# A change to a kernel

A Trainium2 kernel in raw Bass. Each change is traced through the code before it is run; then its result is given, and at the end why.

## The inputs

From the reference program:

~~~python
D_MODEL = 1024
BATCH = 1
SEQ = 256
DEPTH = 2
CHUNK = 64
Q_BLOCK = 128
N_A_LAYERS = DEPTH // 2
N_B_LAYERS = DEPTH - N_A_LAYERS
DIFF_HEADS = 8
DIFF_HEAD_DIM = D_MODEL // (2 * DIFF_HEADS)
DIFF_V_DIM = 2 * DIFF_HEAD_DIM
SB_HEADS = 16
SB_HEAD_DIM = D_MODEL // SB_HEADS
PEER_HEADS = 8
PEER_N_KEYS = 128
PEER_N_EXPERTS = PEER_N_KEYS * PEER_N_KEYS
PEER_TOPK = 16
PEER_QUERY_DIM = 128
PEER_HALF = PEER_QUERY_DIM // 2
PEER_TOKEN_BLOCK = 128
ROPE_THETA = 10000.0
LN_EPS = 1e-5
RMS_EPS = 1e-5
DEEPNORM_ALPHA = (2.0 * DEPTH) ** 0.25
DEEPNORM_BETA = (8.0 * DEPTH) ** -0.25
DEPTH_2 = 4
N_MIXERS = 3
D_FF = 4 * D_MODEL
RMS_EPS_2 = 1e-6
N_BUCKETS = 32
MAX_DISTANCE = 128
N_BIAS_HEADS = 16
A_HEADS = 16
A_HEAD_DIM = 64
IDX_HEADS = 8
IDX_DIM = 64
TOPK_MAX = 256
A_IN = A_HEADS * A_HEAD_DIM + 2 * A_HEAD_DIM + IDX_HEADS * IDX_DIM + IDX_DIM + IDX_HEADS
B_HEADS = 16
B_KV_HEADS = 4
B_HEAD_DIM = 64
WINDOW = 128
B_IN = (B_HEADS + 2 * B_KV_HEADS) * B_HEAD_DIM
def setup_inputs(seed=0):
    out = dict(first_inputs(seed))
    for name, value in second_inputs(seed + 1).items():
        if name != "x":
            out[name + "_2"] = value
    return out
def setup_inputs(seed=0):
    import zlib
    import numpy as np
    out = dict(_drawn_inputs(seed))
    spreads = {}
    factors = {'a_q_gain_2': 8.0,
     'a_k_gain_2': 8.0,
     'b_q_gain_2': 8.0,
     'b_k_gain_2': 8.0,
     'c_q_a_gain_2': 8.0,
     'c_kv_a_gain_2': 8.0,
     'c_q_gain_2': 8.0,
     'c_k_gain_2': 8.0}
    for name, (base, spread) in spreads.items():
        noise = np.random.default_rng([zlib.crc32(name.encode()), seed]).standard_normal(out[name].shape)
        drawn = base * np.exp(spread * noise) if base else spread * noise
        out[name] = __import__('jax').numpy.asarray(drawn.astype(out[name].dtype))
    for name, factor in factors.items():
        out[name] = (out[name] * factor).astype(out[name].dtype)
    return out
~~~

## The kernel

This version passes the check below. Parts that the changes do not touch are left out, as marked.

~~~python
import itertools
import math
from contextlib import ExitStack
import numpy as np
import concourse.bass as bass
from concourse import mybir
F32 = mybir.dt.float32
F32R = mybir.dt.float32r
U32 = mybir.dt.uint32
I32 = mybir.dt.int32
ALU = mybir.AluOpType
ACT = mybir.ActivationFunctionType
AX = mybir.AxisListType
P = 128
T = 256
NT = T // P
D = 1024
KB = D // P
BANK = 512
SLOTS = 4
SLOT_COLS = 512
FF = 4 * D
FB = FF // P
HD = 64
HEADS = 16
DIFF_V = 128
PEER_HEADS, PEER_KEYS, TOPK, SEL = 8, 128, 16, 128
IDX_HEADS, K_SEL = 8, 64
KV_HEADS = 4
Q_RANK, KV_RANK, NOPE, ROPE, QK = 256, 128, 64, 32, 96
# ... lines 31 to 63 left out
ROUTE_AT = (1, 3, 4, 6)
ROPE_COLS = 2304
# ... lines 66 to 71 stand in the diff
STICK_TURN, PIECE_COLS = 8, 256
STICK_PIECES = (10, 11, 13, 14, 16, 17, 19, 20, 22, 23, 25, 26)
# ... lines 74 to 102 left out
def constants():
    c = np.zeros((P, CONST_WIDTH), np.float32)
    def put(name, value):
        at, width = CONST_COLS[name]
# ... lines 107 to 120 left out
    ang = np.arange(T, dtype=np.float32)[:, None] * inv[None, :]
# ... lines 122 to 140 left out
        before = self.total
# ... lines 142 to 145 left out
        self.bank, self.filled, self.freed, self.free = bank, filled, freed, freed - 1
class Chunk:
    def columns(self, k, at, w):
        return self.view[:, k, at:at + w]
class HalvedChunk(Chunk):
    def columns(self, k, at, w):
        if w == SLOT_COLS:
            return self.halves[:, :, k, :]
        return self.halves[:, at // PIECE_COLS, k, at % PIECE_COLS:at % PIECE_COLS + w]
def build(nc, A, out):
    es = ExitStack()
    with es:
# ... lines 158 to 211 left out
        sums = sb("sums", [P, 64])
# ... lines 213 to 219 left out
        ang = sb("ang", [P, NT, 4, ROPE])
        keysT = heads_arena[:, KB * T + D:KB * T + 2 * D].rearrange("p (h k) -> p h k", h=PEER_HEADS)
        scores = y[:, :, 0:2048]
        peer_qT = heads_arena[:, 0:D].rearrange("p (b t) -> p b t", t=P)
# ... lines 224 to 253 left out
        psum = [es.enter_context(nc.psum_tensor(f"psum{b}", [P, BANK], F32)) for b in range(8)]
        rel_bias = sb("rel_bias", [P, HEADS])
        neg_sink = sb("neg_sink", [P, HEADS])
# ... lines 257 to 263 left out
        def small_at(name):
            at, width = SMALL_COLS[name]
            return small[:, at:at + width]
# ... lines 267 to 275 left out
        psum_filled = [sem(f"psum_filled{b}") for b in range(8)]
        psum_freed = [sem(f"psum_freed{b}") for b in range(8)]
# ... lines 278 to 287 left out
        bias_read = sem("bias_read")
# ... lines 289 to 324 left out
        angle_ready = sem("angle_ready")
        sine_ready = sem("sine_ready")
# ... lines 327 to 347 left out
        def group(bank, times=1, fill=True):
            g = Group(bank, fills[bank] + 1, frees[bank] + 1)
            fills[bank] += times if fill else 0
            frees[bank] += times
            return g
# ... lines 353 to 445 left out
        class Piece:
# ... lines 447 to 454 left out
            def columns(self, k, at=0, w=PIECE_COLS):
                return self.view[:, k, at:at + w]
        class KeptPiece:
# ... lines 458 to 461 left out
            def columns(self, k, at=0, w=PIECE_COLS):
                return self.view[:, k, at:at + w]
        class PlacedPiece:
# ... lines 465 to 468 left out
            def columns(self, k, at=0, w=PIECE_COLS):
                return self.views[k // 4][:, k % 4, at:at + w]
# ... lines 471 to 474 left out
        def maps_turned(t, banks):
            parts = [([maps[t][:, b + j, 0, :] for j in range(4)], xT[:, b:b + 4, t * P:(t + 1) * P]) for b in (0, 4)]
            return Turn(parts, banks)
        def diff_turned(t, banks):
            qs = [([y[:, t, (b + j) * P:(b + j + 1) * P] for j in range(4)], diff_q[t][:, b:b + 4, :]) for b in (0, 4)]
            return Turn(qs + turn_tile(y[:, :, D:2 * D], diff_k, t), banks)
        class Second:
            def __init__(self):
# ... lines 483 to 488 stand in the diff
                for j in range(n):
# ... lines 490 to 495 stand in the diff
                self.o = [Piece(src, n, 2 + n % 2) for n, src in enumerate(column_pieces(A["w_o_a"][0], 0)[0:2])]
# ... lines 497 to 499 left out
                self.peer_q = [Piece(src, n, 2 + n % 2) for n, src in enumerate(column_pieces(A["peer_w_q"][0], 0)[0:2])]
                self.peer_q += [KeptPiece(peer_chunks[1], n, 2 + n) for n in range(2)]
                self.scores = [group(4 + b) for b in range(4)]
        class Stick:
            def __init__(self, t):
                self.t, self.norm, self.keys, banks = t, (2, t), 32, (2 * t, 2 * t + 1)
# ... lines 506 to 510 left out
                queries = column_pieces(A["w_q_b"][0], 0)
# ... lines 512 to 526 left out
            def heads(self, b):
# ... lines 528 to 585 left out
        diff_out_blocks = [(c, 0, n * SLOT_COLS, SLOT_COLS, 0, group(1 + n)) for n, c in enumerate(diff_out_chunks)]
        later_blocks[3] = diff_block(1, 3, 3)
        peer_turn = Turn(turn_tile(x, xT, 0), (4, 5))
# ... lines 589 to 600 stand in the diff
        for run in LN_RUNS:
            ln_root[run] = root_asked.plan()
            if run == (0, 0):
                diff_root.append(root_asked.plan())
# ... lines 605 to 608 left out
        kept_o = in_weights(A["w_o_b"][0], 0, 3, second.peer_q[3].group)
        mixed.append(plan_mixed(1))
        ln_in[EARLY_RUNS[0]] = plan_rows()
        stick = [Stick(0)]
        mixed.append(plan_mixed(2))
        ln_in[EARLY_RUNS[1]] = plan_rows()
        stick.append(Stick(1))
        mixed.append(plan_mixed(3))
        ln_in[EARLY_RUNS[2]] = plan_rows()
# ... lines 618 to 624 stand in the diff
        for slot, buffers in ((1, (6, 7)), (2, (0, 1))):
            picks = [n for n in range(WINDOWS * SEL) if n % GATHER_SLOTS in buffers]
# ... lines 627 to 633 left out
        for run, groups in ln_in.items():
# ... lines 635 to 771 left out
        def _(sp):
# ... lines 773 to 775 left out
            def load_chunks(chunks):
                for c in chunks:
                    if c.after:
                        sp.wait_ge(*c.after)
                    sp.dma_start(c.to, c.src).then_inc(c.sem, 16)
            def load_weights(p, first=0, last=None):
                load_chunks(p.chunks[first:last])
            def load_seam_chunk(c):
                sp.wait_ge(*c.after)
                for ks, loaded in ((slice(0, KB // 2), seam_half_loaded), (slice(KB // 2, KB), c.sem)):
                    sp.dma_start(c.to[:, ks, :], c.src[:, ks, :]).then_inc(loaded, 16)
# ... lines 787 to 797 left out
            def load_ln_rows():
                turned = gain_turn.last
                sp.wait_ge(psum_filled[turned.bank], turned.filled)
# ... lines 801 to 812 left out
            def load_keys(layer):
                sp.dma_start(keysT, A["peer_sub_keys"][layer]).then_inc(keys_loaded, 16)
# ... lines 815 to 832 left out
            for src, rows in ((A["norm_mix"], 4 * KB), (A["norm_mlp"], 4 * KB), (A["c_q_a_gain"], 2), (A["c_kv_a_gain"], 1)):
                sp.dma_start(norm_gains[gain_at:gain_at + rows, :],
                             src.rearrange("n (k p) -> (n k) p", p=P)).then_inc(bias_read, 16)
                gain_at += rows
            sp.dma_start(pos_i[:, :], A["positions"][0].rearrange("(t p) -> p t", p=P),
                         allow_slow_non_contiguous=True).then_inc(bias_read, 16)
            sp.dma_start(rel_bias[0:N_BUCKETS, :], A["rel_bias"]).then_inc(bias_read, 16)
# ... lines 840 to 843 left out
            load_chunks(diff_out_chunks[1:2])
            load_chunks(peer_chunks)
# ... lines 846 to 852 stand in the diff
            load_stick(second.o[0:2])
            load_stick(second.peer_q[0:2])
            scored = second.scores[3]
            sp.wait_ge(psum_filled[scored.bank], scored.filled)
            load_keys(1)
            for s in stick:
                load_stick(s.pieces[0:2])
                if s.t == 0:
                    load_chunks([kept_o])
                    for n in range(2):
                        used = second.o[2 + n].group
                        sp.wait_ge(psum_filled[used.bank], used.filled)
# ... lines 865 to 886 left out
            for t in range(NT):
                for half, g in enumerate(layers[-1].mlp.down[t]):
                    columns = slice(half * BANK, (half + 1) * BANK)
                    sp.wait_ge(psum_freed[g.bank], g.freed)
                    sp.dma_start(out[0, t * P:(t + 1) * P, columns], x[:, t, columns]).then_inc(stored, 16)
            sp.wait_ge(stored, 16 * 2 * NT)
        @block.tensor
        def _(pe):
            def bank_free(g):
                if g.free > 0:
                    pe.wait_ge(psum_freed[g.bank], g.free)
            def copied(g):
                pe.wait_ge(psum_freed[g.bank], g.freed)
            def turns(turn, first=0, last=None):
                for srcs, dst, g in turn.groups[first:last]:
# ... lines 902 to 906 left out
                    mm.then_inc(psum_filled[g.bank], 1)
            def project(blocks, block0=0, turned=None, source=xT, in_parts=False, second_half=None):
                slot_chunk = None
                for n, (c, c0, _, w, t, g) in enumerate(blocks):
# ... lines 911 to 918 left out
                    for k in range(c.rows):
# ... lines 920 to 923 left out
                        if n == 0 and turned and k % 4 == 0:
                            copied(turned[k // 4])
                        if in_parts and k % (KB // FIRST_PARTS) == 0:
                            pe.wait_ge(first_loaded[k * FIRST_PARTS // KB], 32)
# ... lines 928 to 941 stand in the diff
            def turn_prepared(turn, n):
# ... lines 943 to 945 left out
            def map_scores(g, t, h, nk):
                rows = slice(HD * (h % 2), HD * (h % 2) + HD)
                pe.matmul(psum[g.bank][:, 0:nk], diff_q[t][rows, h // 2, :], diff_k[rows, h // 2, 0:nk], start=True, stop=True)\
                    .then_inc(psum_filled[g.bank], 1)
            def attend(att, kind, first=0, last=NT * HEADS, turn=None):
                q, k, v = heads_of(kind)
                for i in range(first, last + 4):
                    if i < last:
                        h, t, nk = unit(i)
                        g = att.s[i]
                        if kind == "latent":
# ... lines 957 to 960 left out
                            pe.matmul(psum[g.bank][:, 0:nk], q(h, t), k(h, nk), start=True, stop=True)\
                                .then_inc(psum_filled[g.bank], 1)
# ... lines 963 to 965 left out
                        elif i % 2 == 0:
                            bank_free(g)
                            pe.matmul(psum[g.bank][:, 0:2 * nk], qT[:, h // 2, t * P:(t + 1) * P], paired_keys(kind, h, nk),
                                      start=True, stop=True).then_inc(psum_filled[g.bank], 1)
# ... lines 970 to 973 left out
                    if first <= i - 2 < last:
# ... lines 975 to 981 left out
                        mm.then_inc(psum_filled[g.bank], 1)
# ... lines 983 to 998 left out
            def turned_piece(c, t):
                to = piece_loaded_to(c)
# ... lines 1001 to 1004 left out
                mm.then_inc(psum_filled[c.group.bank], 1)
            def piece(c, t):
                to = piece_loaded_to(c)
                for k in range(KB):
                    mm = pe.matmul(to[:, 0:PIECE_COLS], xT[:, k, t * P:(t + 1) * P], c.columns(k), start=(k == 0), stop=(k == KB - 1))
                mm.then_inc(psum_filled[c.group.bank], 1)
            def stick_scores(s, b):
# ... lines 1012 to 1021 left out
                mm.then_inc(psum_filled[g.bank], 1)
            def stick_later(s, b):
# ... lines 1024 to 1033 left out
                mm.then_inc(psum_filled[g.bank], 1)
            def stick_values(s, b):
                heads, e = s.heads(b), stick_e[s.t][b % 2]
# ... lines 1037 to 1040 left out
                for n, h in enumerate(heads):
                    to = psum[g.bank][HD * (h % 2):HD * (h % 2) + HD, h // 2 % 4 * P:(h // 2 % 4 + 1) * P]
# ... lines 1043 to 1046 left out
            def stick_step(s, pair):
# ... lines 1048 to 1061 left out
                for j, first in enumerate(STICK_AT[t]):
                    both = (2 * j, 2 * j + 1)
# ... lines 1064 to 1075 left out
            def late_step(s, pair):
# ... lines 1077 to 1085 left out
                if QUERY_PIECES <= pair < QUERY_PIECES + 4:
                    if pair == QUERY_PIECES:
                        copied(s.peer_turn.last)
                    turned_piece(s.peer_q[pair - QUERY_PIECES], t)
                if pair == QUERY_SCORES:
                    pe.wait_ge(keys_loaded, s.keys)
                    for c in s.peer_q:
                        copied(c.group)
# ... lines 1094 to 1106 stand in the diff
                    turns(s.turn)
                for j, first in enumerate(SECOND_AT):
                    turned = s.turned[j]
                    if pair == first:
# ... lines 1111 to 1113 left out
                        for m, g in enumerate(s.s[j]):
                            bank_free(g)
                            map_scores(g, t, 2 * j + m, T)
                    if pair == first + 2:
# ... lines 1118 to 1123 left out
                        mm.then_inc(psum_filled[turned.bank], 1)
# ... lines 1125 to 1137 left out
                    turns(s.o_turn)
            def first_queries():
# ... lines 1140 to 1158 stand in the diff
            def rows_everywhere(run, n):
                g, row0 = ln_in[run][n], n // 2 * ROW_BLOCKS + run[0] * KB + n % 2 * 4
                pe.wait_ge(ln_rows_loaded, 32)
                bank_free(g)
# ... lines 1163 to 1165 left out
                mm.then_inc(psum_filled[g.bank], 1)
# ... lines 1167 to 1178 left out
            def early_input(l, pair):
                if pair == EARLY_TURN:
                    turn_normed(l.x_turn[0], l.normed0)
                if EARLY_CHUNK <= pair < EARLY_CHUNK + KB // 2:
                    c, c0, _, w, t, g = l.in0[0][0]
                    if pair == EARLY_CHUNK:
                        pe.wait_ge(weight_loaded[c.slot], c.loaded)
                        bank_free(g)
# ... lines 1187 to 1191 left out
                    if pair == EARLY_CHUNK + KB // 2 - 1:
                        mm.then_inc(psum_filled[g.bank], 1)
            def experts():
# ... lines 1195 to 1200 stand in the diff
                        else:
                            stick_step(stick[w - 1], pair)
                        if w < WINDOWS - 1:
                            late_step(late[w], pair)
                        if w > 0 and EARLY_ROWS <= pair < EARLY_ROWS + 4:
                            rows_everywhere(EARLY_RUNS[w - 1], pair - EARLY_ROWS)
                        if w < WINDOWS - 1 and LATE_ROWS <= pair < LATE_ROWS + 4:
                            rows_everywhere(late[w].norm, pair - LATE_ROWS)
# ... lines 1209 to 1215 left out
            def index_scores(index):
                t = index.t
                for h, g in enumerate(index.s):
                    half = slice(HD * (h % 2), HD * (h % 2) + HD)
                    bank_free(g)
                    pe.matmul(psum[g.bank][:, 0:(t + 1) * P], qT[half, KB + h // 2, t * P:(t + 1) * P],
                              kT[half, 1, 0:(t + 1) * P], start=True, stop=True).then_inc(psum_filled[g.bank], 1)
# ... lines 1223 to 1350 left out
            def attended_out(l, t):
                groups = l.att.v[t * HEADS // l.att.per:(t + 1) * HEADS // l.att.per]
# ... lines 1353 to 1388 left out
            pe.wait_ge(bias_read, 16 * 6)
            turns(gain_turn)
            bank_free(bias_row_group)
            pe.matmul(psum[bias_row_group.bank][0:HEADS, 0:384], rel_bias[0:N_BUCKETS, :],
                      const_at("bucket_of")[0:N_BUCKETS, :], start=True, stop=True)\
                .then_inc(psum_filled[bias_row_group.bank], 1)
# ... lines 1395 to 1412 left out
        def _(act):
            def filled(g):
                act.wait_ge(psum_filled[g.bank], g.filled)
            def turns(turn, scales=None, first=0, last=None):
                for n, (srcs, dst, g) in enumerate(turn.groups[first:last]):
# ... lines 1418 to 1420 left out
                    act.activation(dst, src, ACT.Copy, scale=scales[n] if scales else 1.0).then_inc(psum_freed[g.bank], 1)
            def outputs(blocks, to):
                for _, _, at, w, t, g in blocks:
                    filled(g)
                    act.activation(to(t, at, w), psum[g.bank][:, 0:w], ACT.Copy).then_inc(psum_freed[g.bank], 1)
# ... lines 1426 to 1430 left out
            def exps(att, sink0=None, first=0, last=NT * HEADS):
                for u in range(first, last):
                    h, t, nk = unit(u)
                    act.wait_ge(psum_freed[att.s[u].bank], att.s[u].freed)
                    if u >= 3:
                        act.wait_ge(psum_filled[att.t[u - 3].bank], att.t[u - 3].filled)
# ... lines 1437 to 1444 left out
            def then(ins):
                steps[0] += 1
                ins.then_inc(act_step, 1)
                return steps[0]
# ... lines 1449 to 1470 left out
            def stick_outputs(s, half):
                act.wait_ge(unit_done.sem, s.done0 + (half + 1) * s.n // 2)
                g = s.out[half]
                act.activation(stick_oT[s.t][:, 4 * half:4 * half + 4, :], psum[g.bank][:, :].rearrange("p (b t) -> p b t", t=P),
                               ACT.Copy).then_inc(psum_freed[g.bank], 1)
            def stick_piece(s, n, kind):
# ... lines 1477 to 1480 left out
                if kind == 0:
                    last = act.activation(stick_kT[:, 2 * n:2 * n + 2, t * P:(t + 1) * P], pairs, ACT.Copy)
                elif kind == 1:
                    for r in range(2):
                        rows = slice(HD * r, HD * r + HD)
                        last = act.activation(stick_q[t][rows, 2 * n:2 * n + 2, r, :], pairs[rows, :, :], ACT.Copy, scale=HD ** -0.5)
# ... lines 1487 to 1496 stand in the diff
                t = s.t
# ... lines 1498 to 1501 left out
                for j, first in enumerate(STICK_AT[t]):
                    both = (2 * j, 2 * j + 1)
                    if pair == first + 1:
                        exps_done[0] = stick_exps_of_scores(s, both)
# ... lines 1506 to 1511 left out
            def late_step(s, pair):
# ... lines 1513 to 1516 left out
                if QUERY_PIECES < pair <= QUERY_PIECES + 4:
# ... lines 1518 to 1520 left out
                    act.activation(peer_qT[:, 2 * n:2 * n + 2, :], psum[g.bank][:, 0:PIECE_COLS].rearrange("p (b t) -> p b t", t=P),
                                   ACT.Copy).then_inc(psum_freed[g.bank], 1)
# ... lines 1523 to 1540 left out
            def gate(w, h):
                e = slice(h * TOPK, (h + 1) * TOPK)
                act.wait_ge(gate_asked.sem, w * PEER_HEADS + h + 1)
# ... lines 1544 to 1558 left out
            def last_pick(n):
                k = n % SEL
                act.wait_ge(dotted.sem, n + 1)
                act.activation(gelu[:, k:k + 1], dots[:, k:k + 1], ACT.Gelu).then_inc(gelu_given.sem, 1)
# ... lines 1563 to 1586 stand in the diff
                    squares(0, y[:, 0, D:2 * D])
                if pair == EARLY_ROOT_IN + 1:
# ... lines 1589 to 1591 left out
            def experts():
                for w in range(WINDOWS):
                    for pair in range(PAIRS_IN_TILE):
# ... lines 1595 to 1598 left out
                        if w == WINDOWS - 1 and pair >= EARLY_SQUARES:
                            early_input(layers[0], pair)
# ... lines 1601 to 1609 stand in the diff
                            gate(w, h + 2)
# ... lines 1611 to 1614 left out
            def squares(t, to):
                act.activation(to, x[:, t, :], ACT.Square, accum_out=sums[:, t:t + 1])\
# ... lines 1617 to 1625 left out
            def high_part(m, q, i=0):
# ... lines 1627 to 1632 left out
                act.activation(split_piece[n][0][:, :], raw_piece[n], ACT.Copy).then_inc(high_ready.sem, 1)
            def split_input(l, t):
                for j, (_, dst, g) in enumerate(l.mlp_turn[t].groups):
                    act.wait_ge(psum_freed[g.bank], g.freed)
                    act.activation(split_x[0][:, 4 * j:4 * j + 4, t * P:(t + 1) * P], dst, ACT.Copy).then_inc(x_high.sem, 1)
            def mlp(l):
                m = l.mlp
                def hidden_high_part(n, i=0):
# ... lines 1641 to 1643 left out
                    for b, g in enumerate(m.up[n]):
                        act.activation(hidden[:, n % 2, b * T:(b + 1) * T], psum[g.bank][:, T:2 * T], ACT.Copy).then_inc(hidden_copied.sem, 1)
# ... lines 1646 to 1664 left out
            def keys_apart(part, t, at, pairs):
# ... lines 1666 to 1668 left out
                heads = psum[g.bank][:, 0:P * pairs].rearrange("p (b t) -> p b t", t=P)
                to = kT[:, at:at + 2 * pairs, here].rearrange("p (b r) t -> p b r t", r=2)
# ... lines 1671 to 1736 left out
            def latent(l):
# ... lines 1738 to 1746 left out
                def keys(t, first=0, last=None):
                    for _, _, at, w, _, g in l.kv_blocks[t][first:last]:
# ... lines 1749 to 1753 left out
                        act.activation(k96[:, t, h * QK:(h + n) * QK].rearrange("p (h d) -> p h d", d=QK)[:, :, 0:NOPE],
                                       src[:, :, 0:NOPE], ACT.Copy).then_inc(psum_freed[g.bank], 1)
# ... lines 1756 to 1815 left out
        def _(dve):
            steps = [0]
            def then(ins):
                steps[0] += 1
                ins.then_inc(dve_step, 1)
                dve.wait_ge(dve_step, steps[0])
# ... lines 1822 to 1827 left out
            def filled(g):
                dve.wait_ge(psum_filled[g.bank], g.filled)
            def copied(g):
                dve.wait_ge(psum_freed[g.bank], g.freed)
# ... lines 1832 to 1861 left out
            def attend(att, kind, mask0=None, sink0=None, first=0, last=NT * HEADS, between=None):
                scale = QK ** -0.5 if kind == "latent" else HD ** -0.5
                for i in range(first, last + 5):
# ... lines 1865 to 1893 left out
                    if u >= first and (u + 1) % att.per == 0:
# ... lines 1895 to 1903 left out
                        to = y if kind == "diff" else o
# ... lines 1905 to 1914 left out
            def layer_norm(k, t):
# ... lines 1916 to 1929 left out
                for n, op in enumerate((ALU.mult, ALU.mult, ALU.add, ALU.add)):
                    g, part = ln_in[k, t][n], x[:, t, n % 2 * BANK:(n % 2 + 1) * BANK]
                    if n == 2:
                        yield
# ... lines 1934 to 1937 left out
                        copied(ln_in[k, t][2])
                    dve.tensor_tensor(part, part, psum[g.bank][:, :], op).then_inc(psum_freed[g.bank], 1)
# ... lines 1940 to 1946 stand in the diff
                    found = [mark(dve.max(v[:, n:n + 8], row)) for row, v, _ in chains]
                    for (row, v, i), m in zip(chains, found):
# ... lines 1949 to 1985 left out
                dve.wait_ge(routed.sem, w * PEER_HEADS + h + 1)
            def shares(w, h):
                e = slice(h * TOPK, (h + 1) * TOPK)
                dve.wait_ge(gate_given.sem, w * PEER_HEADS + h + 1)
# ... lines 1990 to 2032 left out
            def stick_step(s, pair):
                t = s.t
                for j, first in enumerate(STICK_AT[t]):
                    both = (2 * j, 2 * j + 1)
# ... lines 2037 to 2058 left out
            def norm_given(l, n, root, to):
                roots(l.root[root], 1)
                dve.tensor_scalar(to, x[:, n % NT, :], rstd[:, 0:1], None, ALU.mult).then_inc(normed.sem, 1)
# ... lines 2062 to 2097 left out
            def second_step(s, pair):
                for at, n, half in SECOND_ROPES:
                    if pair == at:
                        block, heads = later_blocks[1] if n == 1 else s.block, SLOT_COLS // HD // 2
                        last = (at, n, half) == SECOND_ROPES[-1]
                        rope(block, half * heads, (half + 1) * heads, in_ready.sem if last else None)
                        if last:
                            dve.wait_ge(in_ready.sem, diff_in0 + 3)
                for j, first in enumerate(SECOND_AT):
                    turned, probsT = s.turned[j], second_probsT[j % 2]
# ... lines 2108 to 2116 left out
                    if pair == first + 4:
# ... lines 2118 to 2120 left out
                        dve.tensor_copy(probsT, psum[turned.bank][:, :].rearrange("p (b t) -> p b t", t=P)).then_inc(psum_freed[turned.bank], 1)
# ... lines 2122 to 2129 left out
            def experts():
# ... lines 2131 to 2135 left out
                rope(later_blocks[2])
                dve.wait_ge(x_loaded, 16)
# ... lines 2138 to 2147 stand in the diff
                shares(0, 1)
                dve.wait_ge(bias_written, 16)
                second_norm = sublayer_norm(second.t)
                for w in range(WINDOWS):
                    for pair in range(PAIRS_IN_TILE):
# ... lines 2153 to 2167 left out
                        if w == 0:
                            second_step(second, pair)
                            if pair in SECOND_NORM_STEPS:
                                next(second_norm, None)
                        elif w <= NT:
                            stick_step(stick[w - 1], pair)
                        if w <= NT:
                            late_step(late[w], pair)
                            if pair == STICK_NORM_STEPS[0]:
                                norm = layer_norm(*late[w].norm)
                            if pair in STICK_NORM_STEPS:
# ... lines 2179 to 2188 stand in the diff
                        elif w < WINDOWS - 1:
                            if pair == ROUTE_NEXT[0]:
                                steps = routes(w + 1)
                            if pair in ROUTE_NEXT:
                                next(steps, None)
# ... lines 2194 to 2221 left out
            def queries(l, t, done=None):
                copied((l.in0 if t == 0 else l.in1)[1][-1][-1])
                normalise(y[:, t, 0:D].rearrange("p (n d) -> p n d", d=HD), HEADS, HD, l.root[f"q{t}"], (), RMS_EPS_2,
                          sq_at(t, HEADS, HD), done=done)
# ... lines 2226 to 2236 left out
            def window_keys(l, t, done=None):
                copied((l.in0 if t == 0 else l.in1)[2][-1][-1])
                v = y[:, t, D:D + KV_HEADS * HD].rearrange("p (n d) -> p n d", d=HD)
                gains = [(0, small_at(name)) for name in ("b_k_gain", "b_q_gain")]
                normalise(v, KV_HEADS, HD, l.root[f"k{t}"], gains, RMS_EPS_2, sq_at(t, KV_HEADS, HD))
                for r in range(2):
                    last = dve.tensor_copy(kdup[:, t, :].rearrange("p (n r d) -> p n r d", r=2, d=HD)[:, :, r, :], v)
                    if r == 0 or done is None:
                        then(last)
                    else:
# ... lines 2247 to 2252 stand in the diff
                    then(dve.tensor_scalar(a, const_at("inv_freq"), pos_f[:, t:t + 1], None, ALU.mult))
                    then(dve.tensor_scalar(k, a, 1.0 / (2 * math.pi), ROUNDER, ALU.mult, ALU.add))
                    then(dve.tensor_scalar(k, k, -ROUNDER, None, ALU.add))
                    for c in (TWO_PI_1, TWO_PI_2, TWO_PI_3):
                        then(dve.scalar_tensor_tensor(a, k, -c, a, ALU.mult, ALU.add))
                    then(dve.tensor_scalar(ang[:, t, 1, 0:half], a, PI_BELOW, -PI_BELOW, ALU.min, ALU.max))
                    then(dve.scalar_tensor_tensor(k, a, -1.0, a, ALU.mult, ALU.min))
                    last = dve.tensor_scalar(ang[:, t, 1, half:ROPE], k, math.pi / 2, None, ALU.add)
# ... lines 2261 to 2266 stand in the diff
                    then(dve.tensor_copy(ang[:, t, 0, :].rearrange("p (r d) -> p r d", r=2), over(c, 2)))
                    then(dve.tensor_scalar(ang[:, t, 3, 0:half], s, -1.0, None, ALU.mult))
                    then(dve.tensor_copy(ang[:, t, 3, half:ROPE], s))
# ... lines 2270 to 2284 left out
            def latent_heads(l, t, part, done=None):
                rows, to = (y[:, t, 0:HEADS * QK], qT) if part == "q" else (k96[:, t, :], kT)
# ... lines 2287 to 2309 left out
            def mlp(l):
                m = l.mlp
                def square(n, i=0):
                    both, sq = hidden[:, n % 2, :], squared[:, n % 2, :]
# ... lines 2314 to 2319 left out
                    dve.scalar_tensor_tensor(sq, both, 0.0, both, ALU.max, ALU.mult).then_inc(hidden_squared.sem, 1)
# ... lines 2321 to 2370 left out
            def selected(l):
                queries(l, 0, prepared.sem)
# ... lines 2373 to 2378 left out
                queries(l, 1, prepared.sem)
                select(1)
            def window(l):
# ... lines 2382 to 2385 left out
                queries(l, 1, prepared.sem)
# ... lines 2387 to 2426 left out
        def _(pool):
            def gathers(w):
                rows = A["peer_uv"].rearrange("l e d -> (l e) d")
                for k in range(SEL):
                    n, h = w * SEL + k, k // TOPK
                    if k % TOPK == 0:
                        pool.wait_ge(routed.sem, w * PEER_HEADS + h + 1)
                    if n >= GATHER_SLOTS:
                        pool.wait_ge(value_mixed.sem, n - GATHER_SLOTS + 1)
                    elif n in ring_free:
                        pool.wait_ge(psum_filled[ring_free[n].bank], ring_free[n].filled)
# ... lines 2438 to 2463 left out
            def then(ins):
                steps[0] += 1
                ins.then_inc(pool_step, 1)
                pool.wait_ge(pool_step, steps[0])
            def latent_heads(rows, to, t, scale, first, gain, done):
                v = rows[:, t, 0:HEADS * QK].rearrange("p (h d) -> p h d", d=QK)
                r = to[:, :, t * P:t * P + ROPE]
                turned, half = v[:, :, NOPE:QK], ROPE // 2
# ... lines 2472 to 2477 left out
                pool.tensor_tensor(turned, turned, r, ALU.add).then_inc(done, 1)
            before = None
            for l in layers:
                if l.kind == 2:
                    pool.wait_ge(heads_rooted.sem, l.rooted + 1)
                    latent_heads(y, qT, 1, rstd[:, HEADS:2 * HEADS], NOPE, small_at("c_q_gain"), second_rotated.sem)
                    pool.wait_ge(heads_rooted.sem, l.rooted + 2)
                    latent_heads(k96, kT, 1, rstd[:, 2 * HEADS:3 * HEADS], 0, small_at("c_k_gain"), second_rotated.sem)
# ... lines 2486 to 2540 left out
~~~

## The check

Each version is built for the chip and then run in the instruction-level simulator with its race detector on. The run must end, and the outputs must be finite and agree with the reference within bounds. A version can fail by a data race, a semaphore race, a deadlock, NaN or inf, wrong values, a read of memory that it has not written, or a refusal by the build. The simulator fills memory that was never written with NaN and refuses most reads of bytes that still belong to an earlier tile.

## Change 1, to the kernel above

~~~diff
--- before.py
+++ after.py
@@ -66,6 +66,10 @@
 SECOND_COPY, SECOND_TURN, SECOND_O_TURN = 5, 7, 34
 SECOND_ROPES = ((1, 1, 0), (2, 1, 1), (6, 0, 0), (7, 0, 1))
 SECOND_AT = (9, 11, 13, 15, 17, 19, 21, 23)
+SECOND_BLOCK = 1
+HEAD_PAIRS_AT = {1: 0, 2: 8, 3: 28}
+FIRST_ROUTE_AT = (3, 4, 5, 6)
+ANGLES_AT = 50
 SECOND_NORM_STEPS, SECOND_NORM_ROOT = (30, 31, 33, 34), 32
 PAIRS_IN_TILE = SEL // 2
 NORM_ADD, NORM_STEPS, NORM_ROOT = 2, (3, 5, 6, 7), 4
@@ -483,6 +487,7 @@
                 self.t, self.norm, self.keys = 1, (0, 1), 16
                 self.block = diff_block(1, 0, 2)
                 self.turn = diff_turned(1, (3, 4, 5, 6))
+                plan_heads(2, 7)
                 n = HEADS // 2
                 self.probs0, self.done0 = probs_ready.plan(HEADS), unit_done.plan(n)
                 self.s, self.turned = [], []
@@ -490,6 +495,7 @@
                     self.s.append([group(2 + m) for m in range(2)])
                     self.turned.append(group(4 + j % 2))
                 self.values = [group(6 + j % 2, fill=False) for j in range(n // 2)]
+                plan_heads(3, 6)
                 self.o_turn = maps_turned(1, (4, 5))
                 self.out = self.o_turn.done
                 half_release[:] = [(psum_filled[self.block[-1].bank], self.block[-1].filled)] * 2
@@ -589,12 +595,14 @@
         released = diff_out_blocks[0][-1]
         peer_chunks = [halved_chunk(A["peer_w_q"][0], 0, high_heads, high_heads_loaded, 32, (psum_filled[released.bank], released.filled)),
                        in_weights(A["peer_w_q"][0], 1, 3, later_blocks[3][-1])]
-        peer_q = [group(6)]
-        peer_scores = [group(0), group(1)]
+        peer_q = [group(6), group(7)]
+        peer_scores = [[group(bank) for bank in banks] for banks in ((0, 1), (5, 6))]
         for n, bank in ((4, 2), (5, 3), (1, 4)):
             later_blocks[n] = diff_block(1, n, bank)
-        peer_q.append(group(7))
-        peer_scores += [group(5), group(6)]
+        pair_q, pair_scores = {}, {}
+        def plan_heads(heads, bank):
+            pair_q[heads], pair_scores[heads] = group(bank), [group(6), group(7)]
+        plan_heads(1, 7)
         ring_free = {0: diff_out_blocks[1][-1], 2: later_blocks[4][-1], 4: later_blocks[5][-1], 6: later_blocks[1][-1]}
         ln_root, ln_done = {}, {}
         diff_root = [root_asked.plan()]
@@ -618,7 +626,8 @@
         late = [second] + stick
         for s in late:
             ln_in[s.norm] = s.rows
-        scores_at = [peer_scores] + [s.scores for s in late]
+        scores_at = [[peer_scores[0][1], peer_scores[1][1]] + [pair_scores[heads][1] for heads in (1, 1, 2, 2, 3, 3)]]
+        scores_at += [[s.scores[1]] * 4 + [s.scores[3]] * 4 for s in late]
         slot_release[0] = half_release[1 - stick[1].peer_q[0].half]
         kept_until = stick[1].o[1].group
         slot_release[3] = (psum_filled[kept_until.bank], kept_until.filled)
@@ -846,7 +855,7 @@
             load_ln_rows()
             sp.wait_ge(x_ready, 1)
             load_kept(0, A["w_o_a"][0], 2)
-            queried = peer_q[0]
+            queried = pair_q[1]
             sp.wait_ge(psum_filled[queried.bank], queried.filled)
             sp.wait_ge(bias_written, 16)
             load_kept(1, A["w_o_a"][0], 3)
@@ -928,14 +937,21 @@
                         mm = pe.matmul(psum[g.bank][:, 0:w], source[:, block0 + k, t * P:(t + 1) * P],
                                        c.columns(k, c0, w), start=(k == 0), stop=(k == c.rows - 1))
                     mm.then_inc(psum_filled[g.bank], 1)
-            def query_chunk(c, g):
+            def queries_of(c, g, heads):
                 pe.wait_ge(c.sem, c.loaded)
                 bank_free(g)
-                for j in range(SLOT_COLS // P):
+                for j, h in enumerate(heads):
                     for k in range(KB):
-                        mm = pe.matmul(psum[g.bank][:, j * P:(j + 1) * P], c.columns(k, j * P, P),
+                        mm = pe.matmul(psum[g.bank][:, j * P:(j + 1) * P], c.columns(k, h % 4 * P, P),
                                        xT[:, k, 0:P], start=(k == 0), stop=(k == KB - 1))
                 mm.then_inc(psum_filled[g.bank], 1)
+            def scores_of_heads(groups, heads):
+                for c, g in enumerate(groups):
+                    bank_free(g)
+                    for j, h in enumerate(heads):
+                        mm = pe.matmul(psum[g.bank][:, j * P:(j + 1) * P], peer_qT[c * HD:(c + 1) * HD, h, :],
+                                       keysT[c * HD:(c + 1) * HD, h, :], start=True, stop=True)
+                    mm.then_inc(psum_filled[g.bank], 1)
             def turn_normed(turn, n):
                 pe.wait_ge(normed.sem, n + 1)
                 turns(turn)
@@ -1094,13 +1110,14 @@
                     scores_of(s.scores)
             def second_step(s, pair):
                 c, _, _, w, t, g = s.block
-                if pair < KB // 2:
-                    if pair == 0:
+                n = pair - SECOND_BLOCK
+                if 0 <= n < KB // 2:
+                    if n == 0:
                         bank_free(g)
-                    for k in (2 * pair, 2 * pair + 1):
+                    for k in (2 * n, 2 * n + 1):
                         mm = pe.matmul(psum[g.bank][:, 0:w], xT[:, k, t * P:(t + 1) * P], c.columns(k, 0, w),
                                        start=(k == 0), stop=(k == KB - 1))
-                    if pair == KB // 2 - 1:
+                    if n == KB // 2 - 1:
                         mm.then_inc(psum_filled[g.bank], 1)
                 if pair == SECOND_TURN:
                     pe.wait_ge(in_ready.sem, diff_in0 + 3)
@@ -1140,19 +1157,26 @@
                 pe.wait_ge(*ln_done[0, 0])
                 turns(peer_turn)
                 copied(peer_turn.last)
-                query_chunk(peer_chunks[0], peer_q[0])
+                for h in range(2):
+                    queries_of(peer_chunks[0], peer_q[h], (h,))
                 pe.wait_ge(keys_loaded, 16)
-                copied(peer_q[0])
-                scores_of(peer_scores[0:2])
+                for h in range(2):
+                    copied(peer_q[h])
+                    scores_of_heads(peer_scores[h], (h,))
                 project([later_blocks[n] for n in (4, 5, 1)])
-                query_chunk(peer_chunks[1], peer_q[1])
-                copied(peer_q[1])
-                scores_of(peer_scores[2:4], 4)
-            def scores_of(groups, head0=0):
+            def first_step(pair):
+                for heads, at in HEAD_PAIRS_AT.items():
+                    both = (2 * heads, 2 * heads + 1)
+                    if pair == at:
+                        queries_of(peer_chunks[heads // 2], pair_q[heads], both)
+                    if pair == at + 2:
+                        copied(pair_q[heads])
+                        scores_of_heads(pair_scores[heads], both)
+            def scores_of(groups):
                 for b, g in enumerate(groups):
                     bank_free(g)
                     for j in range(4):
-                        h, c = head0 + b // 2 * 4 + j, b % 2
+                        h, c = b // 2 * 4 + j, b % 2
                         mm = pe.matmul(psum[g.bank][:, j * P:(j + 1) * P], peer_qT[c * HD:(c + 1) * HD, h, :],
                                        keysT[c * HD:(c + 1) * HD, h, :], start=True, stop=True)
                     mm.then_inc(psum_filled[g.bank], 1)
@@ -1195,6 +1219,7 @@
                 for w in range(WINDOWS):
                     for pair in range(PAIRS_IN_TILE):
                         if w == 0:
+                            first_step(pair)
                             second_step(second, pair)
                         elif w == WINDOWS - 1:
                             early_input(layers[0], pair)
@@ -1487,10 +1512,26 @@
                 else:
                     last = act.activation(y[:, t, 2 * D + n * PIECE_COLS:2 * D + (n + 1) * PIECE_COLS], src, ACT.Copy)
                 last.then_inc(psum_freed[g.bank], 1)
-            def scores_of(groups, t, head0=0):
+            def queries_of(g, heads):
+                filled(g)
+                act.activation(peer_qT[:, heads[0]:heads[-1] + 1, :], psum[g.bank][:, 0:P * len(heads)].rearrange("p (b t) -> p b t", t=P),
+                               ACT.Copy).then_inc(psum_freed[g.bank], 1)
+            def scores_of_heads(groups, heads):
+                for c, g in enumerate(groups):
+                    filled(g)
+                    at, n = (c * PEER_HEADS + heads[0]) * PEER_KEYS, len(heads) * PEER_KEYS
+                    act.activation(scores[:, 0, at:at + n], psum[g.bank][:, 0:n], ACT.Copy).then_inc(psum_freed[g.bank], 1)
+            def first_step(pair):
+                for heads, at in HEAD_PAIRS_AT.items():
+                    both = (2 * heads, 2 * heads + 1)
+                    if pair == at + 1:
+                        queries_of(pair_q[heads], both)
+                    if pair == at + 3:
+                        scores_of_heads(pair_scores[heads], both)
+            def scores_of(groups, t):
                 for b, g in enumerate(groups):
                     filled(g)
-                    at = (b % 2 * PEER_HEADS + head0 + b // 2 * 4) * PEER_KEYS
+                    at = (b % 2 * PEER_HEADS + b // 2 * 4) * PEER_KEYS
                     act.activation(scores[:, t, at:at + BANK], psum[g.bank][:, :], ACT.Copy)\
                         .then_inc(psum_freed[g.bank], 1)
             def stick_step(s, pair):
@@ -1563,24 +1604,20 @@
                 act.wait_ge(weights_ready.sem, LAST_PAIR + n % 2 + 1)
                 make_diagonal(n)
             def first_queries():
-                def queries(n):
-                    g = peer_q[n]
-                    filled(g)
-                    act.activation(peer_qT[:, 4 * n:4 * n + 4, :], psum[g.bank][:, :].rearrange("p (b t) -> p b t", b=4),
-                                   ACT.Copy).then_inc(psum_freed[g.bank], 1)
                 root(ln_root[0, 0], 1)
                 outputs([later_blocks[3]], to_y)
                 turns(peer_turn)
-                act.wait_ge(angle_ready, 1)
-                act.activation(ang[:, :, 2, 0:ROPE], ang[:, :, 1, 0:ROPE], ACT.Sin).then_inc(sine_ready, 1)
-                queries(0)
-                scores_of(peer_scores[0:2], 0)
+                for h in range(2):
+                    queries_of(peer_q[h], (h,))
+                for h in range(2):
+                    scores_of_heads(peer_scores[h], (h,))
                 gate(0, 0)
                 outputs([later_blocks[n] for n in (4, 5)], to_y)
                 gate(0, 1)
                 outputs([later_blocks[1]], to_y)
-                queries(1)
-                scores_of(peer_scores[2:4], 0, 4)
+            def sines():
+                act.wait_ge(angle_ready, 1)
+                act.activation(ang[:, :, 2, 0:ROPE], ang[:, :, 1, 0:ROPE], ACT.Sin).then_inc(sine_ready, 1)
             def early_input(l, pair):
                 if pair == EARLY_SQUARES:
                     act.wait_ge(*ln_done[3, 0])
@@ -1601,9 +1638,12 @@
                         elif w > 0 and pair == NORM_ROOT:
                             root(ln_root[EARLY_RUNS[w - 1]], 1)
                         if w == 0:
+                            first_step(pair)
                             second_step(second, pair)
                         elif w <= NT:
                             stick_step(stick[w - 1], pair)
+                        elif pair == ANGLES_AT + 1:
+                            sines()
                         if w <= NT:
                             late_step(late[w], pair)
                         if pair % PAIRS == ROUTE_AT[-1] and h + 2 < PEER_HEADS:
@@ -1940,7 +1980,7 @@
                 dve.wait_ge(*ln_done[k, t])
             def route(w, h):
                 t = w % NT
-                copied(scores_at[w][1 if h < 4 else 3])
+                copied(scores_at[w][h])
                 tops, places = (a.rearrange("p (h c k) -> p h c k", c=2, k=TOPK) for a in (top_v, top_i))
                 s = [scores[:, t, (c * PEER_HEADS + h) * PEER_KEYS:(c * PEER_HEADS + h + 1) * PEER_KEYS] for c in range(2)]
                 def best_eight(chains, n):
@@ -2138,10 +2178,6 @@
                 add_to_x(diff_out_blocks, ALPHA)
                 whole(layer_norm(0, 0))
                 rope(later_blocks[3])
-                dve.wait_ge(bias_read, 16 * 6)
-                angles()
-                dve.tensor_tensor(small_at("c_k_gain")[:, 0:NOPE], small_at("c_k_gain")[:, 0:NOPE], small_at("c_q_gain")[:, 0:NOPE], ALU.mult)
-                then(dve.tensor_scalar(neg_sink[:, :], small_at("b_sinks"), -1.0, None, ALU.mult))
                 whole(route(0, 0))
                 whole(route(0, 1))
                 shares(0, 0)
@@ -2179,10 +2215,14 @@
                                 next(norm, None)
                         if w == WINDOWS - 1:
                             early_input(layers[0], pair)
+                            if pair == ANGLES_AT:
+                                turned = angles()
+                            if pair in (ANGLES_AT, ANGLES_AT + 2):
+                                next(turned, None)
                         if h + 2 < PEER_HEADS:
                             if at == 0:
                                 steps = route(w, h + 2)
-                            if at in ROUTE_AT:
+                            if at in (FIRST_ROUTE_AT if w == 0 and h == 0 else ROUTE_AT):
                                 next(steps, None)
                             if at == PAIRS - 1:
                                 shares(w, h + 2)
@@ -2247,6 +2287,9 @@
                         last.then_inc(done, 1)
             def angles():
                 half = ROPE // 2
+                dve.wait_ge(bias_read, 16 * 6)
+                dve.tensor_tensor(small_at("c_k_gain")[:, 0:NOPE], small_at("c_k_gain")[:, 0:NOPE], small_at("c_q_gain")[:, 0:NOPE], ALU.mult)
+                then(dve.tensor_scalar(neg_sink[:, :], small_at("b_sinks"), -1.0, None, ALU.mult))
                 then(dve.tensor_copy(pos_f[:, :], pos_i[:, :]))
                 for t in range(NT):
                     a, k = ang[:, t, 0, 0:half], ang[:, t, 3, 0:half]
@@ -2261,6 +2304,7 @@
                     if t < NT - 1:
                         then(last)
                 last.then_inc(angle_ready, 1)
+                yield
                 dve.wait_ge(sine_ready, 1)
                 for t in range(NT):
                     s, c = ang[:, t, 2, 0:half], ang[:, t, 2, half:ROPE]
~~~

### Trace

1. Hunks in order.
- Constants: `SECOND_BLOCK = 1`, `HEAD_PAIRS_AT = {1: 0, 2: 8, 3: 28}`, `FIRST_ROUTE_AT`, `ANGLES_AT = 50`.
- `Second.__init__`: `plan_heads(2, 7)` after the turn, `plan_heads(3, 6)` after `values`.
- Plan: `peer_q` on banks 6 and 7; `peer_scores` on (0,1) and (5,6); `plan_heads(1, 7)`.
- `scores_at[0]`: one entry per head; the late entries become eight long.
- SP: `queried = pair_q[1]`.
- PE: `queries_of`, `scores_of_heads`, `first_step`; second block moved to pairs 1 to 4.
- ACT: the same helpers; `sines` split out and called at w=3, pair 51.
- DVE: `copied(scores_at[w][h])`; `angles` becomes a generator run at pairs 50 and 52 of w=3, taking the `bias_read` wait, the c_k_gain product and `neg_sink` with it.

2. Do the bank plans match PE issue order? Bank 6 is planned as peer_q[0], peer_scores[1][1], pair_scores[1][0], the turn's group, pair_scores[2][0], values[0] and values[2], pair_q[3], pair_scores[3][0]. PE issues query head 0, scores head 1, scores at pair 2, the turn at pair 7 (`SECOND_TURN`), scores at pair 10, values, query at pair 28, scores at pair 30. `SECOND_AT` starts at 9 and a unit's probsT is copied by DVE at `first + 4` = 13, so values follow pair 10. The orders agree.

3. Bank 7: peer_q[1], pair_q[1] (pair 0), pair_scores[1][1] (pair 2), pair_q[2] (8), pair_scores[2][1] (10), values[1] and values[3], pair_scores[3][1] (30). The last unit starts at 23 and its probsT arrives at DVE pair 27. The PE line that computes values is left out; a slot at pair 28 or 29 precedes pair 30. The query at 28 uses bank 6, not 7, so it does not overtake values[3]. values[2] covers units 4 and 5 (17 and 19, copied at 23), so its release falls before 28 unless hidden lines delay it.

4. Are the counters right when `values` have `fill=False`? `group` then adds only to `frees`; the next `group(6)` gets `filled = fills + 1`, which the query's `then_inc(psum_filled...)` reaches. Every new group has one fill (PE) and one free (ACT). Bank 5 runs peer_turn, peer_scores[1][0], second turn; banks 0 and 1 keep their places; bank 2 runs later_blocks[4], then second.block at pairs 1 to 4.

5. First trip. PE: query 0 to bank 6, query 1 to bank 7, `copied(peer_q[0])`, scores to banks 0 and 1, `copied(peer_q[1])`, scores to banks 5 and 6. ACT runs `queries_of` twice, then the four score copies, in that order, before `gate(0, 0)`. DVE `route(0, 0)` needs only peer_scores[0][1]. ACT's gate depends on DVE routes whose score copies are already issued. No cycle.

6. Loop handshake: PE pair 0 query, ACT pair 1 copy, PE pair 2 scores, ACT pair 3 copy, DVE `route(0, 2)` first step at pair 3 through `FIRST_ROUTE_AT`. Does DVE pair 3 wait for an ACT step that needs DVE later? In ACT the copy stands in `first_step(3)`, and DVE's dots and weights lines stand before its route lines in the pair. The last route step is still at 6, where ACT's `gate(0, 2)` (`ROUTE_AT[-1]`) stands. Heads 4 and 5 are copied at ACT pair 11, read from pair 17; heads 6 and 7 at 31, read from 33. Heads 3, 5 and 7 share their neighbour's groups. `shares` at 7 is unchanged.

7. Does waiting only on the c=1 group cover c=0? ACT copies c=0 first, and the Trainium skill's tensor-engine page gives ScalarE a strict FIFO. The c=1 copy's increment therefore follows c=0's.

8. Shapes: heads (2,3) give psum `[:, 0:256]` as (2,128) into `peer_qT[:, 2:4, :]`. Scores go to `(c * 8 + 2) * 128`, width 256, matching route's `(c * PEER_HEADS + h) * PEER_KEYS`. Chunk columns are `h % 4 * P`: head 3 gives 384, which HalvedChunk maps to half 1, offset 128. `heads // 2` picks chunks 0, 1, 1. Two column groups in one bank finish one after the other, so `start` clearing the bank's bits costs nothing.

9. Longer lives. Chunk 0 is now read until PE pair 0; its SP guard moved to `pair_q[1]`, filled after that last read. Chunk 1 sits in slot 3; `kept_o` overwrites that slot only after `second.peer_q[3].group`, since `KeptPiece(peer_chunks[1], ...)` reads it later still. xT columns 0:P are read to pair 28; second's `maps_turned(1, ...)` writes only P:2P, and Stick(0) belongs to w=1. keysT is replaced by `load_keys(1)` after second.scores[3].

10. peer_qT (`heads_arena[:, 0:D]`) is now live until pair 30. second's own queries write it after `SECOND_O_TURN` 34. Could diff_q[1], turned at pair 7, share those columns? Its definition is left out, so this cannot be settled; no printed line shows an overlap. scores are y tile 0, while second's blocks go to y tile 1.

11. Second block: n = 0..3 at pairs 1..4 covers k = 0..7; ACT copies at `SECOND_COPY` 5 and DVE ropes at 6 and 7. Still ahead of the turn at 7.

12. Removed DVE block: its `bias_read` wait of 96 guarded pos_i; the wait now stands at the top of `angles`. PE has its own `pe.wait_ge(bias_read, 16 * 6)`. Six increments match four gain loads, positions and rel_bias. ang, neg_sink and the c_k_gain product serve the later layers, which DVE reaches after `experts()`; Pool's use waits on `heads_rooted` in a kind-2 layer. Diff rope uses precede the old `angles()` result in part (`rope(later_blocks[2])`), so they do not depend on it.

13. `angles` pieces: DVE 50 runs to the yield with `angle_ready` at 1; ACT reaches `sines()` through the last `elif`, w=3 > NT, at 51; DVE 52 waits `sine_ready` and finishes, the second `next` having a default. ACT 51 needs nothing from DVE 52 in printed lines. `turned` is assigned at 50 before use.

14. Forecast: no fault follows from the printed lines. The riskiest new access is the later use of peer_qT beside second's attention; its write after use is closed by `filled(g)` on second.peer_q, but a hidden alias with diff_q[1] remains possible. Next is the pair-30 wait on values[3], closed by the plan order. A pass is expected.

Verdict before the run: it passes the check (chance of passing: 77 in 100).

### Result

The version passed the check. It also gave the right result on a Trainium2 chip.

## Why change 1 passed

A near version failed with a data race:

~~~text
PsumBankConflict: PSUM bank conflict (core 0): PE WRITE(psum0) and the earlier PE WRITE(psum0) both use PSUM bank 0, partitions 0-31, and nothing orders them: the earlier instruction is PE instruction #181 and engine PE is only synchronized with PE instructions through #172. PSUM collision: two Tensor Engine matmuls from different row tiles (stationary operands at SBUF partitions 0 and 64, tiling mode 64x128) write the same PSUM bank quadrant (partitions 0-127 and 0-127) without ordering. The PE array runs different row tiles of one tiling mode concurrently; on trn2 this is NRT error 1004 (PSUM_COLLISION) at 4 or more fp32 columns per matmul and silently wrong sums at 1-2 columns.
[cut]
~~~

From that version to this one (the hunks that bear on the fault; 4 others are left out):

~~~diff
--- before.py
+++ after.py
@@ -595,10 +597,11 @@
                        in_weights(A["peer_w_q"][0], 1, 3, later_blocks[3][-1])]
         peer_q = [group(6), group(7)]
-        peer_scores = [group(0), group(1)]
+        peer_scores = [[group(bank) for bank in banks] for banks in ((0, 1), (5, 6))]
         for n, bank in ((4, 2), (5, 3), (1, 4)):
             later_blocks[n] = diff_block(1, n, bank)
         pair_q, pair_scores = {}, {}
-        for heads in HEAD_PAIRS_AT:
-            pair_q[heads], pair_scores[heads] = group(7), group(7)
+        def plan_heads(heads, bank):
+            pair_q[heads], pair_scores[heads] = group(bank), [group(6), group(7)]
+        plan_heads(1, 7)
         ring_free = {0: diff_out_blocks[1][-1], 2: later_blocks[4][-1], 4: later_blocks[5][-1], 6: later_blocks[1][-1]}
         ln_root, ln_done = {}, {}
@@ -943,12 +946,11 @@
                                        xT[:, k, 0:P], start=(k == 0), stop=(k == KB - 1))
                 mm.then_inc(psum_filled[g.bank], 1)
-            def scores_of_heads(g, heads):
-                bank_free(g)
-                for c in range(2):
+            def scores_of_heads(groups, heads):
+                for c, g in enumerate(groups):
+                    bank_free(g)
                     for j, h in enumerate(heads):
-                        at = (c * len(heads) + j) * P
-                        mm = pe.matmul(psum[g.bank][:, at:at + P], peer_qT[c * HD:(c + 1) * HD, h, :],
+                        mm = pe.matmul(psum[g.bank][:, j * P:(j + 1) * P], peer_qT[c * HD:(c + 1) * HD, h, :],
                                        keysT[c * HD:(c + 1) * HD, h, :], start=True, stop=True)
-                mm.then_inc(psum_filled[g.bank], 1)
+                    mm.then_inc(psum_filled[g.bank], 1)
             def turn_normed(turn, n):
                 pe.wait_ge(normed.sem, n + 1)
@@ -1515,10 +1517,9 @@
                 act.activation(peer_qT[:, heads[0]:heads[-1] + 1, :], psum[g.bank][:, 0:P * len(heads)].rearrange("p (b t) -> p b t", t=P),
                                ACT.Copy).then_inc(psum_freed[g.bank], 1)
-            def scores_of_heads(g, heads):
-                filled(g)
-                n = len(heads) * PEER_KEYS
-                to = scores[:, 0, :].rearrange("p (c k) -> p c k", c=2)[:, :, heads[0] * PEER_KEYS:heads[0] * PEER_KEYS + n]
-                act.activation(to, psum[g.bank][:, 0:2 * n].rearrange("p (c k) -> p c k", c=2), ACT.Copy)\
-                    .then_inc(psum_freed[g.bank], 1)
+            def scores_of_heads(groups, heads):
+                for c, g in enumerate(groups):
+                    filled(g)
+                    at, n = (c * PEER_HEADS + heads[0]) * PEER_KEYS, len(heads) * PEER_KEYS
+                    act.activation(scores[:, 0, at:at + n], psum[g.bank][:, 0:n], ACT.Copy).then_inc(psum_freed[g.bank], 1)
             def first_step(pair):
                 for heads, at in HEAD_PAIRS_AT.items():
~~~

The easiest place to break is the split of one head's two score halves. In `scores_of_heads` the stationary operand `peer_qT[c * HD:(c + 1) * HD, h, :]` starts at SBUF partition 0 for c = 0 and at 64 for c = 1, so the halves are different row tiles. The message states that the PE array runs different row tiles of one tiling mode concurrently, and the PSUM page says software must keep them out of one bank at the same time.

Here `for c, g in enumerate(groups):` gives each half its own group, from banks (0, 1), (5, 6) or (6, 7). All matmuls into one bank between two `bank_free(g)` calls share a c. When bank 6 passes from head 1's c = 1 to heads 2 and 3's c = 0, `bank_free(g)` waits for ACT's copy.

The near version used one `g` for both halves, planned by `peer_scores = [group(0), group(1)]`, with `bank_free(g)` once and `for c in range(2):` inside. The message reports psum0 written from partitions 0 and 64, with PE synchronized with itself only through #172 while the earlier write is #181. That pair is likely head 0's c = 0 and c = 1. Disjoint columns did not help, since the conflict is per bank and quadrant. The older `scores_of` already separated halves by `b % 2`.

The trace in hindsight. The pass was forecast without its main reason: no step asks which row tile a score matmul uses, and step 14 names peer_qT reuse as "the riskiest new access". Step 8 comes nearest, but weighs only the `start` flag for columns sharing a bank. Steps 2 to 4 recount correctly as bank order and counters. Step 10 rested on the left-out diff_q definition and on an unprinted `QUERY_PIECES`; step 3 on the left-out values line. The simulator pass found no conflict from either on its run, and the chip run gave right values.

To carry over. When matmuls of one tiling mode whose stationary operands start at different SBUF partitions, such as 0 and 64, are regrouped, check that each row tile writes its own PSUM bank or quadrant, or that a wait or an explicit drain separates them; disjoint columns of one bank quadrant are not enough.
